# A change to a kernel

A Trainium2 kernel in raw Bass. Each change is traced through the code before it is run; then its result is given, and at the end why.

## The inputs

From the reference program:

~~~python
D_MODEL = 1024
BATCH = 1
SEQ = 256
DEPTH = 1
D_MIX = D_MODEL
ATTN_HEADS = 8
ATTN_HD = 64
ATTN_W = ATTN_HEADS * ATTN_HD
MOBA_BLOCK = 256
MOBA_TOPK = 3
Q_BLOCK = 128
REC_HEADS = 4
REC_DK = 128
REC_DV = 128
REC_W = REC_HEADS * REC_DK
REC_VW = REC_HEADS * REC_DV
REC_CHUNK = 64
PEER_HEADS = 8
PEER_NKEYS = 128
PEER_N = PEER_NKEYS * PEER_NKEYS
PEER_DKEY = 256
PEER_TOPK = 16
PEER_TOKEN_BLOCK = 128
NORM_EPS = 1e-6
IN_WIDTHS = [ATTN_W, ATTN_W, ATTN_W, REC_W, REC_W, REC_VW, REC_VW]
IN_COLS = sum(IN_WIDTHS)
IN_SPLITS = [int(c) for c in np.cumsum(IN_WIDTHS)[:-1]]
DEPTH_2 = 2
CHUNK = 64
HEAD_DIM = 64
CONV_WIDTH = D_MODEL // 2
LRU_WIDTH = D_MODEL // 2
CONV_GROUPS = CONV_WIDTH // HEAD_DIM
LRU_HEADS = LRU_WIDTH // HEAD_DIM
SHORT_CONV_K = 3
LRU_CONV_K = 4
RG_C = 8.0
SB_HEADS = D_MODEL // HEAD_DIM
D_FF = ((8 * D_MODEL // 3 + 255) // 256) * 256
N_MOD = 6
EPS = 1e-6
_drawn_inputs = setup_inputs
def setup_inputs(seed=0):
    out = dict(first_inputs(seed))
    for name, value in second_inputs(seed + 1).items():
        if name != "x":
            out[name + "_2"] = value
    return out
def setup_inputs(seed=0):
    import zlib
    import numpy as np
    out = dict(_drawn_inputs(seed))
    spreads = {}
    factors = {'norm2_g': 4.53,
     'l0_mix_norm_2': 5.714,
     'l0_conv_b_b_2': 64.0,
     'l0_rg_a_b_2': 200.0,
     'l0_rg_x_b_2': 200.0,
     'l0_ffn_norm_2': 43.364,
     'l1_mix_norm_2': 200.0,
     'l1_q_norm_2': 200.0,
     'l1_k_norm_2': 200.0,
     'l1_ffn_norm_2': 53.483}
    for name, (base, spread) in spreads.items():
        noise = np.random.default_rng([zlib.crc32(name.encode()), seed]).standard_normal(out[name].shape)
        drawn = base * np.exp(spread * noise) if base else spread * noise
        out[name] = __import__('jax').numpy.asarray(drawn.astype(out[name].dtype))
    for name, factor in factors.items():
        out[name] = (out[name] * factor).astype(out[name].dtype)
    return out
~~~

## The kernel

This version passes the check below. Parts that the changes do not touch are left out, as marked.

~~~python
from contextlib import ExitStack
import numpy as np
import concourse.bass as bass
from concourse import mybir
F32 = mybir.dt.float32
F32R = mybir.dt.float32r
I32 = mybir.dt.int32
U32 = mybir.dt.uint32
ALU = mybir.AluOpType
ACT = mybir.ActivationFunctionType
AX = mybir.AxisListType
P = 128
# ... lines 13 to 18 left out
PH, NK, TOPK = 8, 128, 16
SLOTS = PH * TOPK
FF = 2816
FU = FF // P
# ... lines 23 to 26 left out
LAYERS = [("inproj", 14), ("outproj", 4), ("peerq", 8), ("ada", 32), ("l0in", 10), ("l0out", 4),
          ("ffn0", FU), ("qkv", 12), ("l1out", 4), ("ffn1", FU)]
UNIT0, UNITS = {}, {}
_at = 0
for _name, _n in LAYERS:
    UNIT0[_name], UNITS[_name] = _at, _n
    _at += _n
UNIT_COLS = {"ada": 3072, "ffn0": 3072, "ffn1": 3072}
# ... lines 35 to 43 stand in the diff
COL = {}
_at = 0
for _name, _n in COLS:
    COL[_name] = (_at, _n)
    _at += _n
NCOLS = _at
LEVELS = [128, 64, 32, 16, 8, 4, 2, 1]
def at_head(i, c):
    return 4 * (i // 2) + i % 2 + 2 * c if i < 4 else (i - 4) + 2 * c
def build(nc, xT, cols_d, w_d, alibi_d, masks_d, ident_d, tri_d, blk_d, sbmask_d, iota_d, subk_d, rg_d,
          u_d, v_d, out):
    with ExitStack() as ctx:
        def sb(name, shape, dt=F32):
# ... lines 57 to 63 stand in the diff
        sq = sb("sq", [P, KT, T])
        rstd = sb("rstd", [P, T])
        lnv = sb("lnv", [P, T])
        cols = sb("cols", [P, NCOLS])
        ones = sb("ones", [P, P])
        ident = sb("ident", [P, P])
        mcol = sb("mcol", [P, 96])
        gain = sb("gain", [P, 4, 8])
        silc = sb("silc", [P, 8])
        small = sb("small", [P, 64])
        S = {}
        ARENA = 32000
        first = ExitStack()
        xn = first.enter_context(nc.sbuf_tensor("xn", [P, KT, T], F32))
        arena = first.enter_context(nc.sbuf_tensor("arena", [P, ARENA], F32))
        def place(base, items, on=arena):
            at, arena = base, on
            for name, shape, *dt in items:
                n = int(np.prod(shape))
                v = arena[:, at:at + n]
                if dt:
                    v = v.bitcast(dt[0])
                if len(shape) == 2:
                    v = v.rearrange("p (a b) -> p a b", b=shape[1])
                elif len(shape) == 3:
                    v = v.rearrange("p (a b c) -> p a b c", b=shape[1], c=shape[2])
                S[name] = v
                at += n
            assert at <= on.shape[1], (at, items[0][0])
            return at
        place(0, [("qf", (4, 256)), ("fT", (4, 256)), ("lf", (4, 256)), ("kk", (4, 256)), ("cum", (4, 256)),
                  ("D0", (4, 256)), ("D1", (4, 256)), ("K0", (4, 256)), ("K1", (4, 256)),
                  ("Q0", (4, 256)), ("Q1", (4, 256)), ("irow", (2, 512)), ("grow", (2, 512)),
                  ("qa", (4, 256)), ("ka", (4, 256)), ("va", (2, 512)), ("STd", (4, 2, 128)), ("ST01", (4, 128)),
# ... lines 98 to 112 stand in the diff
        second = sb("second", [P, 12544])
        for n, shape in [(f"{n}{i}", [P, 256]) for i in (0, 1) for n in ("fh", "fl")] + \
                        [("yh", [P, KT, T]), ("yl", [P, KT, T]), ("xl", [P, KT, T])] + \
                        [(f"{n}{i}", [P, 2048]) for i in (0, 1) for n in ("whi", "wlo")] + \
                        [(f"{n}{i}", [P, 1024]) for i in (0, 1) for n in ("dhi", "dlo")]:
            tensor = sb(n, shape)
            S[n] = tensor[:, :, :] if len(shape) == 3 else tensor[:, :]
        xl = S["xl"]
        place(0, [("rxp", (4, 259)), ("gg", (4, 256)), ("ac", (4, 256)), ("prod", (4, 258)), ("xr", (4, 256)),
# ... lines 122 to 124 left out
        place(0, [(f"{n}{i}", (256,)) for i in (0, 1) for n in ("sg", "fa")], second)
        place(0, [("qT", (8, 256)), ("kT", (8, 256)), ("vrow", (2, 1024))] +
                 [(f"{n}{i}", (384,)) for n in ("az", "ez", "lz", "sp", "lk", "ls", "wz") for i in (0, 1)] +
                 [("tri", (128,)), ("blk", (128,)), ("sbmask", (2, 384))], second)
        place(6144, [("rsh", (8, 512)), ("sqh", (2, 512))], second)
# ... lines 130 to 133 left out
        def col(name, i=0, n=1):
            return cols[:, COL[name][0] + i:COL[name][0] + i + n]
        x_in = sem("x_in")
        const_in = sem("const_in")
        peer_in = sem("peer_in")
        late_in = sem("late_in")
        landed = [sem(f"landed{i}") for i in range(RING)]
        unit_done = sem("unit_done")
        unit_out = [sem(f"unit_out{i}") for i in range(2)]
        ffn_used = sem("ffn_used")
        ffn_silu = sem("ffn_silu")
        bank_full = sem("bank_full")
        norm_sq, norm_sum, norm_rs, norm_out = (sem(n) for n in (
            "norm_sq", "norm_sum", "norm_rs", "norm_out"))
        h_new = sem("h_new")
        dve_seq, act_seq, pool_seq = sem("dve_seq"), sem("act_seq"), sem("pool_seq")
        hg_f, hg_lf, hg_kk, hg_cum, hg_d, hg_e, hg_kq, hg_ps, hg_st = (sem(n) for n in (
            "hg_f", "hg_lf", "hg_kk", "hg_cum", "hg_d", "hg_e", "hg_kq", "hg_ps", "hg_st"))
        rec_o, rec_ss, rec_var, rec_rs, rec_row, rec_t, rec_cat = (sem(n) for n in (
# ... lines 153 to 164 stand in the diff
            "xr_ready", "rg_ps", "rg_sig", "lru_t", "lru_c", "lru_l", "lru_d", "lru_s", "lru_ix", "cat0_ready",
            "ac_ready"))
        cat0_full, cat0_hi, z_lo = sem("cat0_full"), sem("cat0_hi"), sem("z_lo")
        w_hi, w_lo, d_hi, d_lo, x_hi, x_lo, f_full, f_hi, f_lo = (sem(n) for n in (
            "w_hi", "w_lo", "d_hi", "d_lo", "x_hi", "x_lo", "f_full", "f_hi", "f_lo"))
        qk_sq, qk_sum, qk_ln, qk_rs, qk_ready, z_ps, z_ln, z_sp, z_ls, z_lk, z_af, z_arg, z_w, z_wm, z_o, z_out = (sem(n) for n in (
            "qk_sq", "qk_sum", "qk_ln", "qk_rs", "qk_ready", "z_ps", "z_ln", "z_sp", "z_ls", "z_lk", "z_af", "z_arg", "z_w", "z_wm",
            "z_o", "z_out"))
        stored = sem("stored")
        class Order:
            def __init__(self, eng, s):
                self.eng, self.s, self.n = eng, s, 0
            def mark(self, ins):
                ins.then_inc(self.s, 1)
                self.n += 1
                return self.n
            def wait(self, n=None):
                self.eng.wait_ge(self.s, self.n if n is None else n)
        H_MIX, H_PEER, H_F, H_L0, H_FFN0, H_L1, H_FINAL = 4, 8, 16, 24, 32, 40, 48
        def wait_unit_out(eng, g, it=0):
# ... lines 185 to 194 left out
                         if UNIT0[n] + j <= g and (UNIT0[n] + j) % 2 == g % 2)
            eng.wait_ge(unit_out[g % 2], it * 2 + (g // 2 + 1 - joined))
        def down_done(f, j):
            return (FU - 1) * f + j + 1
        def looped(eng, lo, hi, body):
            n = (hi - lo) // 4
            with eng.Fori(0, n) as it:
                for u in range(4):
# ... lines 203 to 208 stand in the diff
        @block.sync
        def _(sp):
            def load(u, g, src, it=0):
                sp.dma_start(ring[:, g % RING, 0:src.shape[-1]], src).then_inc(landed[g % RING], 16)
            def wait_slot(g, it=0):
                b = g - RING
                if b < 0:
                    return
# ... lines 217 to 248 left out
        def _(pool):
# ... lines 250 to 252 left out
            g.dma_start(ident[:, :], ident_d).then_inc(const_in, 16)
# ... lines 254 to 257 left out
            seq.wait()
            pool.wait_ge(hg_f, 4)
            g.tensor_scalar(flat(S["kk"]), flat(S["fT"]), -1.0, 1.0, ALU.mult, ALU.add).then_inc(hg_kk, 1)
            pool.wait_ge(hg_kk, 1)
            for i, b in enumerate(LEVELS):
# ... lines 263 to 270 left out
                        wait_unit_out(pool, g_)
                if i >= 2:
                    pool.wait_ge(hg_ps, i - 1)
                g.tensor_tensor(kd[:, :, 0, :], kk[:, :, 0, :], E[:, :, 0, :], ALU.mult).then_inc(hg_kq, 1)
                g.tensor_tensor(qd[:, :, 1, :], qf[:, :, 1, :], E[:, :, 1, :], ALU.mult).then_inc(hg_kq, 1)
            pool.wait_ge(h_new, H_MIX)
            g.dma_start(S["subk"], subk_d).then_inc(peer_in, 16)
# ... lines 278 to 302 stand in the diff
            seq.mark(g.memset(S["prod"][:, :, 0:2], 0.0))
            pool.wait_ge(rg_sig, 8)
            g.tensor_tensor(flat(S["ix"]), flat(S["iT"]), flat(S["xr"]), ALU.mult).then_inc(lru_ix, 1)
            pool.wait_ge(h_new, H_FFN0)
            g.dma_start(S["tri"], tri_d).then_inc(late_in, 16)
            g.dma_start(S["blk"], blk_d).then_inc(late_in, 16)
            g.dma_start(S["sbmask"], sbmask_d).then_inc(late_in, 16)
            pool.wait_ge(late_in, 64)
            for h in range(SBH):
# ... lines 312 to 314 left out
                g.tensor_tensor(w, w, m, ALU.mult).then_inc(z_wm, 1)
        @block.scalar
        def _(act):
# ... lines 318 to 321 left out
            def norm(n, need_h, xn_free=None, shift=None):
# ... lines 323 to 331 left out
                seq.mark(a.activation(lnv[:, :], NORM[:, 0:T], ACT.Ln, scale=1.0 / D, bias=col("eps")))
                seq.wait()
# ... lines 334 to 357 left out
            a.activation(silc[:, :], col("c", 0, 8), ACT.Silu).then_inc(silc_ready, 1)
# ... lines 359 to 363 left out
            a.activation(small[:, 8:12], small[:, 4:8], ACT.Sigmoid).then_inc(lam_b, 1)
# ... lines 365 to 406 left out
            seq.mark(a.activation(S["osm"][:, 40:48], S["osm"][:, 32:40], ACT.Ln, scale=1.0 / P, bias=col("eps")))
            seq.wait()
            a.activation(S["osm"][:, 48:56], S["osm"][:, 40:48], ACT.Exp, scale=-0.5).then_inc(rec_rs, 1)
            for tt in range(TT):
                act.wait_ge(rec_t, tt + 1)
                for h in range(RH):
                    a.activation(S["cat"][:, 4 + h, tt * P:(tt + 1) * P], bank[4 + tt][:, h * P:(h + 1) * P],
                                 ACT.Copy, scale=col("recg", h)).then_inc(rec_cat, 1)
            norm(1, H_MIX)
            for j in range(8):
                read_unit(UNIT0["peerq"] + j, ACT.Copy, flat(S["qpT"][:, 2 * j:2 * j + 2, :]))
            G0 = UNIT0["ada"]
            def ada_row(j, u, it):
                act.wait_ge(unit_done, it * 4 + (G0 + u + 1))
                if not isinstance(j, int) or j >= 2:
                    act.wait_ge(mcol_ps, it * 4 + (u - 1))
# ... lines 423 to 436 stand in the diff
                a.activation(S["gates"][:, tt, :], S["gates"][:, tt, :], ACT.Exp).then_inc(gate_e, 1)
            act.wait_ge(lam_a, 2)
            seq.mark(a.activation(small[:, 24:28], small[:, 20:24], ACT.Exp, scale=-1.0))
# ... lines 440 to 446 stand in the diff
            norm(2, H_PEER)
            split(SPLIT0)
            split(SPLIT0 + 1)
            norm(3, H_F, UNIT0["ada"], shift=mcol[:, 0:8])
            G0 = UNIT0["l0in"]
            act.wait_ge(h_new, H_F)
            for j in range(2):
# ... lines 454 to 464 left out
            for b in range(8):
                act.wait_ge(rg_ps, b // 2 + 1)
                dst = S["rT"] if b < 4 else S["iT"]
                a.activation(dst[:, b % 4, :], bank[2 + b // 2][:, 256 * (b % 2):256 * (b % 2) + 256], ACT.Sigmoid,
                             bias=col("ba" if b < 4 else "bx", b % 4)).then_inc(rg_sig, 1)
            split(G0 + 8)
            act.wait_ge(rg_sig, 4)
            for b in range(LH):
                a.activation(S["aT"][:, b, :], S["rT"][:, b, :], ACT.Exp, scale=small[:, 36 + b:37 + b]
                             ).then_inc(lru_t, 1)
            for b in range(LH):
                a.activation(S["tT"][:, b, :], S["rT"][:, b, :], ACT.Tanh, scale=small[:, 32 + b:33 + b]
# ... lines 477 to 481 left out
            a.activation(flat(S["l2"]), flat(S["tT"]), ACT.Ln, bias=col("one")).then_inc(lru_l, 1)
# ... lines 483 to 486 left out
            for half, src in enumerate((S["cv"], S["hs"])):
# ... lines 488 to 498 left out
            norm(4, H_L0, UNIT0["ffn0"], shift=mcol[:, 24:32])
            def silu(f):
                G0 = UNIT0[f"ffn{f}"]
                n0 = FU * f
                def hidden(j, u, it):
                    act.wait_ge(unit_done, it * 4 + (G0 + u + 1))
                    if not isinstance(j, int) or j >= 2:
                        act.wait_ge(f_full, it * 4 + (n0 + u - 1))
                    a.activation(S[f"sg{u % 2}"], bank[(G0 + u) % 2][:, 0:256], ACT.Silu).then_inc(ffn_silu, 1)
                    act.wait_ge(f_full, it * 4 + (n0 + u + 1))
                    if not isinstance(j, int) or j >= 2:
# ... lines 510 to 526 left out
            norm(5, H_FFN0, UNIT0["qkv"], shift=mcol[:, 48:56])
            G0 = UNIT0["qkv"]
            def qk_log(i):
                act.wait_ge(qk_sum, i + 1)
                a.activation(S["rsh"][:, i, :], bank[2 + i % 2][:, :], ACT.Ln, scale=1.0 / HD, bias=col("eps")
# ... lines 532 to 549 left out
            def z_first(h):
# ... lines 551 to 553 left out
                seq.wait()
                seq.mark(a.activation(S[f"ez{b}"], S[f"az{b}"], ACT.Exp, scale=-1.0))
                seq.wait()
                if h >= 2:
                    act.wait_ge(z_sp, h - 1)
                a.activation(S[f"lz{b}"], S[f"ez{b}"], ACT.Ln, bias=col("one")).then_inc(z_ln, 1)
# ... lines 560 to 578 left out
            norm(6, H_L1, UNIT0["ffn1"], shift=mcol[:, 72:80])
            silu(1)
        @block.vector
        def _(dve):
            v = nc.vector
            seq = Order(dve, dve_seq)
            def norm(n, gains, dst):
                dve.wait_ge(norm_rs, n + 1)
                for k in range(KT):
                    ins = v.scalar_tensor_tensor(dst[:, k, :], hT[:, k, :], gains[:, k:k + 1], rstd[:, :],
                                                 ALU.mult, ALU.mult)
                    ins.then_inc(h_new if dst is hT else norm_out, 1)
            def norm_split(n, gains, shift):
                dve.wait_ge(norm_sum, n + 1)
                norm(n, gains, sq)
                for k in range(KT):
                    dve.wait_ge(x_hi, 8 * (n - 3) + k + 1)
                    v.scalar_tensor_tensor(r32(xl[:, k, :]), sq[:, k, :], shift[:, k:k + 1], xh[:, k, :],
                                           ALU.add, ALU.subtract).then_inc(x_lo, 1)
            def split(g, it=0):
                dve.wait_ge(w_hi, it * 4 + (g - SPLIT0 + 1))
                v.tensor_tensor(r32(S[f"wlo{g % 2}"]), ring[:, g % RING, 0:2048], S[f"whi{g % 2}"],
                                ALU.subtract).then_inc(w_lo, 1)
            def split_down(f, j, it=0):
                g, n = UNIT0[f"ffn{f}"] + j, FU * f + j
                dve.wait_ge(d_hi, it * 4 + (n + 1))
                v.tensor_tensor(r32(S[f"dlo{j % 2}"]), ring[:, g % RING, 2048:3072], S[f"dhi{j % 2}"],
                                ALU.subtract).then_inc(d_lo, 1)
# ... lines 607 to 613 stand in the diff
            seq.n += 1
            seq.wait()
            v.tensor_tensor(small[:, 20:24], small[:, 16:20], col("lam", 0, 4), ALU.max).then_inc(lam_a, 1)
            norm(0, col("norm1", 0, 8), xn)
            dve.wait_ge(lam_b, 1)
            seq.mark(v.tensor_scalar(small[:, 12:16], small[:, 8:12], -1.0, 1.0, ALU.mult, ALU.add))
            seq.wait()
            wait_unit_out(dve, 2)
            wait_unit_out(dve, 3)
            for h in range(RH):
                v.tensor_scalar(S["fT"][:, h, :], S["fT"][:, h, :], small[:, 12 + h:13 + h], small[:, 8 + h:9 + h],
                                ALU.mult, ALU.add).then_inc(hg_f, 1)
            seq.mark(v.memset(flat(S["D1"]), 1.0))
            seq.wait()
            dve.wait_ge(hg_lf, 1)
            for h in range(RH):
                v.tensor_tensor_scan(S["cum"][:, h, :], S["D1"][:, h, :], S["lf"][:, h, :], 0.0, ALU.mult, ALU.add
# ... lines 631 to 654 left out
            def at_logits(i):
# ... lines 656 to 659 left out
                v.tensor_tensor(S[f"L{b}"], bank[4][:, :], S["alibi"][:, i, :], ALU.add).then_inc(at_l, 1)
# ... lines 661 to 666 left out
                seq.wait()
                v.tensor_scalar(m, m, -1.0, None, ALU.mult).then_inc(at_mx, 1)
            def at_norm(i):
# ... lines 670 to 675 left out
                seq.wait()
                for h in range(nh):
                    p = S[f"P{b}"][:, h * w:(h + 1) * w]
                    v.tensor_scalar(p, p, s[:, h:h + 1], None, ALU.mult).then_inc(at_pn, 1)
# ... lines 680 to 691 left out
            for u in range(4, 14):
# ... lines 693 to 707 left out
                if i == 8:
                    dve.wait_ge(hg_ps, 9)
                    dve.wait_ge(hg_st, 15)
                    for c in range(2):
                        o = S["STd"][:, 2 * c:2 * c + 2, :, :].rearrange("p a b t -> p (a b) t")
                        m = ident[:, :].bitcast(I32).unsqueeze(1).broadcast_to([P, 4, P])
# ... lines 714 to 722 left out
            for tt in range(TT):
                dve.wait_ge(rec_ss, tt + 1)
                v.tensor_reduce(S["osm"][:, 32 + 4 * tt:36 + 4 * tt], S["osq"], AX.X, ALU.add).then_inc(rec_var, 1)
# ... lines 726 to 728 left out
            for tt in range(TT):
                o = S[f"orow{tt}"]
                r = S["osm"][:, 48 + 4 * tt:52 + 4 * tt].unsqueeze(2).broadcast_to([P, RH, P])
                seq.mark(v.tensor_tensor(o, bank[2 + tt][:, :].rearrange("p (h e) -> p h e", h=RH), r, ALU.mult))
                seq.wait()
                v.tensor_tensor(flat(o), flat(o), S["grow"][:, tt, :], ALU.mult).then_inc(rec_row, 1)
            for j in range(4):
                g = UNIT0["outproj"] + j
                dve.wait_ge(unit_done, g + 1)
# ... lines 738 to 748 stand in the diff
                seq.mark(last)
                seq.wait()
                for i in range(n):
                    last = v.match_replace(work[:, i, :], top[:, i, 0:8], vals[:, i, :], -3.0e38)
                    v.max_index(pos[:, i, 0:8], top[:, i, 0:8], vals[:, i, :]) if i < n - 1 else None
                seq.mark(v.max_index(pos[:, n - 1, 0:8], top[:, n - 1, 0:8], vals[:, n - 1, :]))
                seq.wait()
                for i in range(n):
                    last = v.max(top[:, i, 8:16], work[:, i, :])
                seq.mark(last)
                seq.wait()
                for i in range(n):
                    last = v.max_index(pos[:, i, 8:16], top[:, i, 8:16], work[:, i, :])
                return last
            dve.wait_ge(peer_in, 32)
# ... lines 764 to 771 stand in the diff
                in1 = a4[:, :, 1, :].unsqueeze(2).broadcast_to([P, PH, 16, 16])
                seq.mark(v.tensor_tensor(S["cand"].rearrange("p h (i j) -> p h i j", i=16), in0, in1, ALU.add))
                seq.wait()
                seq.mark(top16(S["cand"], S["cand2"], S["sc"], S["pos"], PH))
                seq.wait()
                seq.mark(v.tensor_scalar(S["posa"], flat(S["pos"]), 4, None, ALU.logical_shift_right))
                seq.mark(v.tensor_scalar(S["posb"], flat(S["pos"]), 15, None, ALU.bitwise_and))
                seq.wait()
                seq.mark(v.tensor_copy(S["fa"], S["posa"]))
                seq.mark(v.tensor_copy(S["fb"], S["posb"]))
                seq.wait()
                f4 = S["if16"].rearrange("p (h c) i -> p h c i", c=2)
                oh = S["oh"]
                for c, (f, e) in enumerate(((S["fa"], S["e1"]), (S["fb"], S["e2"]))):
                    seq.mark(v.tensor_tensor(oh, f.unsqueeze(2).broadcast_to([P, SLOTS, 16]),
                                             S["iota"].unsqueeze(1).broadcast_to([P, SLOTS, 16]), ALU.is_equal))
                    seq.wait()
                    oh4 = oh.rearrange("p (h k) i -> p h k i", h=PH)
                    seq.mark(v.tensor_tensor(oh4, oh4, f4[:, :, c, :].unsqueeze(2).broadcast_to([P, PH, 16, 16]),
                                             ALU.mult))
                    seq.wait()
                    seq.mark(v.tensor_reduce(e, oh, AX.X, ALU.add))
                    seq.wait()
                seq.mark(v.scalar_tensor_tensor(S["e1"], S["e1"], float(NK), S["e2"], ALU.mult, ALU.add))
                seq.wait()
                v.tensor_copy(S["idx"][:, tt, :], S["e1"]).then_inc(idx_ready, 1)
# ... lines 798 to 822 stand in the diff
                    seq.mark(v.tensor_reduce(t8, g3, AX.X, ALU.add))
                    seq.wait()
                    seq.mark(v.reciprocal(t8, t8))
                    seq.wait()
                    seq.mark(v.tensor_tensor(g3, g3, t8.unsqueeze(2).broadcast_to([P, PH, 16]), ALU.mult))
                    seq.wait()
                    dve.wait_ge(act_gelu, tt + 1)
# ... lines 830 to 865 stand in the diff
            split(SPLIT0)
            split(SPLIT0 + 1)
            dve.wait_ge(h_new, H_F)
            dve.wait_ge(mcol_ready, 4)
            norm_split(3, gain[:, 0, :], mcol[:, 0:8])
            G0 = UNIT0["l0in"]
            dve.wait_ge(pool_seq, 6)
# ... lines 873 to 876 left out
            for k in range(4):
                for b in range(LH):
                    src = S["rxp"][:, b, k:k + T]
                    w = col("wb", 4 * k + b)
                    if k == 0:
                        ins = v.tensor_scalar(S["xr"][:, b, :], src, w, col("bb", b), ALU.mult, ALU.add)
                    else:
                        ins = v.scalar_tensor_tensor(S["xr"][:, b, :], src, w, S["xr"][:, b, :], ALU.mult, ALU.add)
# ... lines 885 to 888 left out
                if k < 3:
                    seq.wait()
# ... lines 891 to 894 left out
            for j in (6, 7):
# ... lines 896 to 898 left out
                v.tensor_tensor(S["prod"][:, c:c + 2, 2:258],
                                bank[(G0 + j) % 2][:, :].rearrange("p (a t) -> p a t", a=2),
                                S["ac"][:, c:c + 2, :], ALU.mult).then_inc(unit_out[(G0 + j) % 2], 1)
# ... lines 902 to 906 left out
            for k in range(3):
                for b in range(4):
                    src = S["prod"][:, b, k:k + T]
                    w = col("wa", 4 * k + b)
                    if k == 0:
                        ins = v.tensor_scalar(S["cv"][:, b, :], src, w, None, ALU.mult)
                    else:
                        ins = v.scalar_tensor_tensor(S["cv"][:, b, :], src, w, S["cv"][:, b, :], ALU.mult, ALU.add)
                    seq.mark(ins)
                seq.wait()
            dve.wait_ge(lru_l, 2)
            v.tensor_tensor(flat(S["l1"]), flat(S["l1"]), flat(S["l2"]), ALU.subtract).then_inc(lru_d, 1)
            for j in (8, 9):
                dve.wait_ge(unit_done, G0 + j + 1)
                c = 2 * (j - 8)
                v.tensor_tensor(flat(S["cv"][:, c:c + 2, :]), bank[(G0 + j) % 2][:, :],
                                flat(S["cv"][:, c:c + 2, :]), ALU.mult).then_inc(unit_out[(G0 + j) % 2], 1)
# ... lines 924 to 926 left out
            seq.mark(v.tensor_tensor(flat(S["bT"]), flat(S["l1"]), flat(S["ix"]), ALU.mult))
            seq.wait()
            for b in range(LH):
                seq.mark(v.tensor_tensor_scan(S["hs"][:, b, :], S["aT"][:, b, :], S["bT"][:, b, :], 0.0,
                                              ALU.mult, ALU.add))
            seq.wait()
            v.tensor_tensor(flat(S["hs"]), flat(S["hs"]), flat(S["gg"]), ALU.mult).then_inc(cat0_full, 1)
            split(G0 + 11)
            for half, src in enumerate((S["cv"], S["hs"])):
# ... lines 936 to 938 left out
            def gated_residual(name, m0, f):
                for j in range(4):
# ... lines 941 to 945 left out
                    for k in (2 * j, 2 * j + 1):
                        ins = v.scalar_tensor_tensor(hT[:, k, :], bank[g % 2][:, 256 * (k % 2):256 * (k % 2) + 256],
                                                     mcol[:, m0 + k:m0 + k + 1], hT[:, k, :], ALU.mult, ALU.add)
                        ins.then_inc(h_new, 1)
            def swiglu(f, m0):
                G0 = UNIT0[f"ffn{f}"]
                def hidden(j, u, it):
                    fa, fh, fl = (S[f"{n}{u % 2}"] for n in ("fa", "fh", "fl"))
                    dve.wait_ge(ffn_silu, it * 4 + (FU * f + u + 1))
                    if not isinstance(j, int) or j >= 2:
                        dve.wait_ge(f_lo, it * 4 + (FU * f + u - 1))
                    v.tensor_tensor(fa, S[f"sg{u % 2}"], bank[(G0 + u) % 2][:, 256:512], ALU.mult
# ... lines 958 to 974 left out
                for k in range(KT):
                    dve.wait_ge(bank_full, 4 * f + k // 2 + 1)
                    v.scalar_tensor_tensor(hT[:, k, :], bank[2 + k // 2][:, 256 * (k % 2):256 * (k % 2) + 256],
                                           mcol[:, m0 + k:m0 + k + 1], hT[:, k, :], ALU.mult, ALU.add
# ... lines 979 to 981 left out
            norm_split(4, gain[:, 1, :], mcol[:, 24:32])
            swiglu(0, 40)
            dve.wait_ge(h_new, H_FFN0)
            norm_split(5, gain[:, 2, :], mcol[:, 48:56])
# ... lines 986 to 988 left out
            for i in range(8):
                dst = flat((S["qT"] if i < 4 else S["kT"])[:, 2 * (i % 4):2 * (i % 4) + 2, :])
                dve.wait_ge(qk_rs, i + 1)
                v.scalar_tensor_tensor(dst, dst, small[:, 44:45] if i < 4 else col("kn"), S["rsh"][:, i, :],
                                       ALU.mult, ALU.mult).then_inc(qk_ready, 1)
# ... lines 994 to 996 left out
            def z_first(h):
# ... lines 998 to 1000 left out
                v.scalar_tensor_tensor(S[f"sp{b}"], z, 0.0, S[f"lz{b}"], ALU.max, ALU.add).then_inc(z_sp, 1)
# ... lines 1002 to 1005 left out
                v.tensor_tensor(S[f"lk{b}"], S[f"sp{b}"], S["sbmask"][:, 0, :], ALU.mult).then_inc(z_lk, 1)
                v.scalar_tensor_tensor(S[f"ls{b}"], z, 1.0, S[f"sp{b}"], ALU.mult, ALU.subtract).then_inc(z_ls, 1)
            def z_second(h):
# ... lines 1009 to 1011 left out
                v.tensor_tensor(S[f"ls{b}"], S[f"ls{b}"], bank[4 + b][:, 0:384], ALU.add).then_inc(z_arg, 1)
# ... lines 1013 to 1025 left out
            norm_split(6, gain[:, 3, :], mcol[:, 72:80])
            swiglu(1, 88)
        @block.tensor
        def _(pe):
# ... lines 1030 to 1048 left out
            def rows(g, src):
# ... lines 1050 to 1083 left out
            def level(i):
# ... lines 1085 to 1092 left out
                for h in range(RH):
                    if i == 0:
                        ins = t.matmul(bank[2][:, h * P:(h + 1) * P], kd[:, h, 0:P], qd[:, h, P:T],
                                       start=True, stop=True)
                        continue
                    for tt in range(TT):
                        at = (2 * (h % 2) + tt) * P
                        ins = t.matmul(bank[2 + h // 2][:, at:at + P], kd[:, h, tt * P:(tt + 1) * P],
# ... lines 1101 to 1117 left out
            def at_transpose(i):
# ... lines 1119 to 1121 left out
                for c in range(4):
                    ins = t.transpose(bank[5][:, c * P:(c + 1) * P], S[f"P{i % 2}"][:, c * P:(c + 1) * P],
                                      ident[:, :])
# ... lines 1125 to 1140 left out
            for u in range(14):
# ... lines 1142 to 1144 left out
                else:
                    rows(u, xn)
# ... lines 1147 to 1172 left out
            for tt in range(TT):
# ... lines 1174 to 1178 left out
                for h in range(RH):
                    ins = t.transpose(bank[4 + tt][:, h * P:(h + 1) * P], S[f"orow{tt}"][:, h, :], ident[:, :])
# ... lines 1181 to 1190 left out
                unit_start(g)
                features(g, xn, (norm_out, 8) if j == 0 else None)
            for q in range(4):
                tt, b = q // 2, [2, 3, 6, 7][q]
                for k in range(4):
                    ins = t.transpose(bank[b][:, k * P:(k + 1) * P],
                                      xn[:, 4 * (q % 2) + k, tt * P:(tt + 1) * P], ident[:, :])
                ins.then_inc(hn_t, 1)
# ... lines 1199 to 1216 stand in the diff
                pe.wait_ge(landed[g % RING], it * 16 + 16 * (g // RING + 1))
                wait_unit_out(pe, g - 2, it)
                w = ring[:, g % RING, :].rearrange("p (k c) -> p k c", k=KT)
                for k in range(KT):
                    ins = t.matmul(bank[g % 2][0:1, 0:ADA_COLS], silc[:, k:k + 1], w[:, k, :],
                                   start=(k == 0), stop=(k == KT - 1))
                ins.then_inc(unit_done, 1)
# ... lines 1224 to 1231 stand in the diff
            def both(j, u, it):
                ada_unit(j, u, it)
                ada_column(j - 1, u - 1, it)
            looped(pe, 1, 32, both)
            ada_column(31, 31, 0)
# ... lines 1237 to 1245 stand in the diff
            G0 = UNIT0["l0in"]
            for j in range(10):
                split_features(G0 + j, xh, xl, 0 if j == 0 else None)
                if j == 4:
                    pe.wait_ge(late_in, 16)
                    pe.wait_ge(xr_ready, 4)
                    for b in range(8):
                        ins = t.matmul(bank[2 + b // 2][:, 256 * (b % 2):256 * (b % 2) + 256], S["rgw"][:, b, :],
# ... lines 1254 to 1262 left out
            def swiglu(f):
                G0 = UNIT0[f"ffn{f}"]
                def gate_up(j, u, it):
                    g = G0 + u
                    pe.wait_ge(w_lo, it * 4 + (g - SPLIT0 + 1))
                    if isinstance(j, int) and j < 2:
# ... lines 1269 to 1272 left out
                    for b in range(2):
                        for k in range(KT):
                            if isinstance(j, int) and j == 0 and b == 0:
# ... lines 1276 to 1281 left out
                def down(j, u, it):
# ... lines 1283 to 1285 left out
                    first = isinstance(j, int) and j == 0
                    last = isinstance(j, int) and j == FU - 1
# ... lines 1288 to 1374 left out
def layout(I):
# ... lines 1376 to 1390 left out
    c = {"norm1": fm(I["norm1_g"]), "norm2": fm(I["norm2_g"]), "normf": fm(I["normf_g"]),
         "lb": fm(I["rec_lb_logits"]), "recg": fm(I["rec_norm_g"]), "c": fm(I["c_2"]),
         "adab": np.concatenate([fm(I["l0_ada_b_2"]), fm(I["l1_ada_b_2"])], axis=1),
         "mix0": fm(I["l0_mix_norm_2"]), "ffng0": fm(I["l0_ffn_norm_2"]), "mix1": fm(I["l1_mix_norm_2"]),
         "ffng1": fm(I["l1_ffn_norm_2"]), "wa": fm(I["l0_conv_a_w_2"]), "wb": fm(I["l0_conv_b_w_2"]),
# ... lines 1396 to 1404 left out
    for i, n in enumerate(("l0_rg_a_w_2", "l0_rg_x_w_2")):
# ... lines 1406 to 1424 left out
    before = (s < t).astype(np.float32)
# ... lines 1426 to 1445 left out
~~~

## The check

Each version is built for the chip and then run in the instruction-level simulator with its race detector on. The run must end, and the outputs must be finite and agree with the reference within bounds. A version can fail by a data race, a semaphore race, a deadlock, NaN or inf, wrong values, a read of memory that it has not written, or a refusal by the build. The simulator fills memory that was never written with NaN and refuses most reads of bytes that still belong to an earlier tile. The race detector takes semaphore waits and drains, with what follows from them, as order. Queue order serves between TensorE's matmuls and transposes, except in the row-tile case below; on another engine it does not order a compute instruction's write after an earlier compute instruction's read, whatever the distance. It also counts as data races, when nothing orders them, two engines on one PSUM bank and 32-partition quadrant, reads included; two matmuls from different row tiles of one tiling mode into one bank and quadrant; and two Pool instructions in which different Q7 cores both read or both write the same 16 partitions, the cores being counted from each operand's start partition. A wait on an engine's compute instruction covers its earlier compute instructions. Most reads of SBUF or PSUM bytes last written under another tensor's name are refused, padding included.

## Change 1, to the kernel above

~~~diff
--- before.py
+++ after.py
@@ -35,9 +35,9 @@
 RING = 4
 RING_COLS = 3072
 ADA_COLS = 384
-GRING = 8
+GRING = 12
 SPLIT0 = UNIT0["l0in"]
-PRIME = 32
+MCOL_AT = 4 * 512
 COLS = [("norm1", 8), ("norm2", 8), ("normf", 8), ("lb", 8), ("recg", 4), ("c", 8), ("adab", 96),
         ("mix0", 8), ("ffng0", 8), ("mix1", 8), ("ffng1", 8), ("wa", 12), ("wb", 16), ("bb", 4),
         ("ba", 4), ("bx", 4), ("lam", 4), ("qn", 1), ("kn", 1), ("one", 1), ("eps", 1)]
@@ -57,7 +57,10 @@
             return ctx.enter_context(nc.sbuf_tensor(name, shape, dt))
         def sem(name):
             return ctx.enter_context(nc.semaphore(name))
-        bank = [ctx.enter_context(nc.psum_tensor(f"bank{i}", [P, 512], F32)) for i in range(8)]
+        psum = ctx.enter_context(nc.psum_tensor("psum", [P, 8 * 512], F32))
+        bank = [psum[:, 512 * i:512 * i + 512] for i in range(8)]
+        xrow = [psum[:, 1024:2048], psum[:, 3072:4096]]
+        vacc = [psum[:, 1024:2048], psum[:, 2048:3072]]
         NORM = bank[7]
         ring = sb("ring", [P, RING, RING_COLS])
         hT = sb("hT", [P, KT, T])
@@ -98,15 +101,15 @@
                   ("L0", (512,)), ("L1", (512,)), ("P0", (512,)), ("P1", (512,)), ("PT0", (4, 128)), ("PT1", (4, 128)),
                   ("alibi", (6, 512)), ("masks", (7, 128), I32), ("osq", (4, 128)), ("orow0", (4, 128)),
                   ("orow1", (4, 128)), ("osm", (64,)), ("cat", (8, 256))])
-        place(0, [("qpT", (16, 256)), ("hnrow", (2, 1024)), ("rows", (GRING, 1024)), ("junk", (2, 1024)),
+        place(0, [("qpT", (16, 256))])
+        place(0, [("acc", (2, 1024)), ("rows", (GRING, 1024)),
                   ("idx", (2, 128), I32), ("gates", (2, 128)), ("act", (2, 128)), ("gel", (128,)),
-                  ("wts", (2, 128)), ("istage", (2, 16), I32), ("astage", (2, 16)), ("tiny", (64,)),
-                  ("mrow", (2, 384)), ("s", (16, 128)), ("s2", (16, 128)),
+                  ("wts", (2, 128)), ("tiny", (64,)),
+                  ("mrow", (2, 384)), ("s0", (16, 128)), ("s1", (16, 128)), ("s2", (16, 128)),
                   ("v16", (16, 16)), ("i16", (16, 16), U32), ("if16", (16, 16)), ("cand", (8, 256)),
                   ("cand2", (8, 256)), ("sc", (8, 16)), ("pos", (8, 16), U32), ("posa", (128,), U32),
                   ("posb", (128,), U32), ("fa", (128,)), ("fb", (128,)), ("e1", (128,)),
                   ("e2", (128,)), ("subk", (16, 128)), ("iota", (16,))])
-        S["acc"] = arena[:, 0:4096].rearrange("p (a b) -> p a b", b=1024)
         S["oh"] = S["s2"].rearrange("p a b -> p (a b)").rearrange("p (a b) -> p a b", b=16)
         first.close()
         xh = sb("xh", [P, KT, T])
@@ -153,12 +156,11 @@
             "rec_o", "rec_ss", "rec_var", "rec_rs", "rec_row", "rec_t", "rec_cat"))
         at_s, at_l, at_mx, at_p, at_pn, at_t, at_pt, at_o, at_cat = (sem(n) for n in (
             "at_s", "at_l", "at_mx", "at_p", "at_pn", "at_t", "at_pt", "at_o", "at_cat"))
-        hn_t, hn_row, sc_ps, sc_in, sc_used, idx_ready, sc_sub, gate_e, dots_kept, act_gelu, wts_ready, acc_ready, po_t = (
-            sem(n) for n in ("hn_t", "hn_row", "sc_ps", "sc_in", "sc_used", "idx_ready", "sc_sub", "gate_e",
-                             "dots_kept", "act_gelu", "wts_ready", "acc_ready", "po_t"))
+        hn_t, sc_ps, sc_in, idx_ready, sc_sub, gate_e, act_gelu, wts_ready, acc_ready, po_t = (
+            sem(n) for n in ("hn_t", "sc_ps", "sc_in", "idx_ready", "sc_sub", "gate_e",
+                             "act_gelu", "wts_ready", "acc_ready", "po_t"))
         row_in = [sem(f"row_in{i}") for i in range(GRING)]
         rows_used = sem("rows_used")
-        staged, waited = sem("staged"), sem("waited")
         silc_ready, mrow_ready, mcol_ps, mcol_ready, lam_a, lam_b = (sem(n) for n in (
             "silc_ready", "mrow_ready", "mcol_ps", "mcol_ready", "lam_a", "lam_b"))
         xr_ready, rg_ps, rg_sig, lru_t, lru_c, lru_l, lru_d, lru_s, lru_ix, cat0_ready, ac_ready = (sem(n) for n in (
@@ -203,6 +205,7 @@
                     body(it * 4 + (lo + u), lo + u, it)
             for j in range(lo + 4 * n, hi):
                 body(j, j, 0)
+        PO_BANK = [6, 7, 1, 2]
         def flat(ap):
             return ap.rearrange("p a b -> p (a b)")
         block = ctx.enter_context(nc.Block())
@@ -278,25 +281,17 @@
             g.dma_start(S["iota"], iota_d).then_inc(peer_in, 16)
             for ph in range(4):
                 tt, table = ph // 2, (u_d, v_d)[ph % 2]
+                if ph == 0:
+                    pool.wait_ge(sc_ps, 8)
                 if ph % 2 == 0:
                     pool.wait_ge(idx_ready, tt + 1)
-                n0 = ph * SLOTS
-                with pool.Fori(0, SLOTS // 32) as it:
-                    for hh in range(2):
-                        pool.wait_ge(rows_used, it * 32 + (n0 + 16 * hh - 16 + PRIME))
-                        pool.sem_inc(waited, 1)
-                        g.tensor_copy(S["istage"][:, hh, :],
-                                      S["idx"][:, tt, bass.ds(it * 32 + 16 * hh, 16)]).then_inc(staged, 1)
-                        pool.wait_ge(staged, it * 2 + (ph * 8 + hh + 1))
-                        pool.sem_inc(waited, 1)
-                        for j in range(16):
-                            n = n0 + 16 * hh + j
-                            if j % 4 == 0:
-                                pool.wait_ge(rows_used, it * 32 + (n + 4 - GRING + PRIME))
-                                pool.sem_inc(waited, 1)
-                            g.indirect_dma_start(S["rows"][:, n % GRING, :], None, table,
-                                                 bass.IndirectOffsetOnAxis(S["istage"][:, hh, j:j + 1], 0)
-                                                 ).then_inc(row_in[n % GRING], 16)
+                for k in range(SLOTS):
+                    n = ph * SLOTS + k
+                    if n >= GRING and n % 2 == 0:
+                        pool.wait_ge(rows_used, n - GRING + 2)
+                    g.indirect_dma_start(S["rows"][:, n % GRING, :], None, table,
+                                         bass.IndirectOffsetOnAxis(S["idx"][:, tt, k:k + 1], 0)
+                                         ).then_inc(row_in[n % GRING], 16)
             pool.wait_ge(h_new, H_F)
             g.dma_start(S["rgw"], rg_d).then_inc(late_in, 16)
             seq.mark(g.memset(S["rxp"][:, :, 0:3], 0.0))
@@ -423,14 +418,11 @@
                 a.activation(S["mrow"][0:1, u % 2, :], bank[(G0 + u) % 2][0:1, 0:ADA_COLS], ACT.Copy
                              ).then_inc(unit_out[(G0 + u) % 2], 1)
             for q in range(8):
-                if q == 4:
-                    for j in range(4):
-                        ada_row(j, j, 0)
                 act.wait_ge(sc_ps, q + 1)
-                if q == 4:
-                    act.wait_ge(sc_used, 1)
-                a.activation(flat(S["s"][:, 4 * (q % 4):4 * (q % 4) + 4, :]), bank[[4, 5, 2, 3][q % 4]][:, :],
+                a.activation(flat(S[f"s{q // 4}"][:, 4 * (q % 4):4 * (q % 4) + 4, :]), bank[4 + q % 2],
                              ACT.Copy).then_inc(sc_in, 1)
+            for j in range(4):
+                ada_row(j, j, 0)
             looped(act, 4, 32, ada_row)
             for tt in range(TT):
                 act.wait_ge(sc_sub, tt + 1)
@@ -440,7 +432,7 @@
             seq.wait()
             a.activation(small[:, 28:32], small[:, 24:28], ACT.Ln, bias=col("one")).then_inc(lam_b, 1)
             for tt in range(TT):
-                act.wait_ge(dots_kept, 8 * (tt + 1))
+                act.wait_ge(rows_used, SLOTS * (2 * tt + 1))
                 if tt:
                     act.wait_ge(wts_ready, 1)
                 a.activation(S["gel"], S["act"][:, tt, :], ACT.Gelu).then_inc(act_gelu, 1)
@@ -607,7 +599,6 @@
             def read_unit(g, dst):
                 dve.wait_ge(unit_done, g + 1)
                 v.tensor_copy(dst, bank[g % 2][:, :]).then_inc(unit_out[g % 2], 1)
-            v.memset(small[:, 0:4], 0.0).then_inc(rows_used, PRIME)
             dve.wait_ge(x_in, 48)
             v.tensor_tensor(small[:, 4:8], col("lb", 0, 4), col("lb", 4, 4), ALU.subtract).then_inc(lam_a, 1)
             v.tensor_scalar(small[:, 16:20], col("lam", 0, 4), -1.0, None, ALU.mult).then_inc(dve_seq, 1)
@@ -738,11 +729,6 @@
                 h2 = flat(hT[:, 2 * j:2 * j + 2, :])
                 v.tensor_tensor(h2, bank[g % 2][:, :], h2, ALU.add).then_inc(h_new, 1)
             norm(1, col("norm2", 0, 8), xn)
-            for q in range(4):
-                tt, b = q // 2, [2, 3, 6, 7][q]
-                dve.wait_ge(hn_t, q + 1)
-                v.tensor_copy(S["hnrow"][:, tt, 512 * (q % 2):512 * (q % 2) + 512], bank[b][:, :]
-                              ).then_inc(hn_row, 1)
             def top16(vals, work, top, pos, n):
                 for i in range(n):
                     last = v.max(top[:, i, 0:8], vals[:, i, :])
@@ -764,8 +750,8 @@
             for tt in range(TT):
                 dve.wait_ge(sc_in, 4 * tt + 4)
                 v16, i16 = S["v16"], S["i16"]
-                top16(S["s"], S["s2"], v16, i16, 16).then_inc(sc_used, 1)
-                dve.wait_ge(sc_used, tt + 1)
+                seq.mark(top16(S[f"s{tt}"], S["s2"], v16, i16, 16))
+                seq.wait()
                 seq.mark(v.tensor_copy(flat(S["if16"]), flat(i16)))
                 a4 = v16.rearrange("p (h c) i -> p h c i", c=2)
                 in0 = a4[:, :, 0, :].unsqueeze(3).broadcast_to([P, PH, 16, 16])
@@ -798,25 +784,25 @@
                 g3 = S["gates"][:, tt, :].rearrange("p (h k) -> p h k", h=PH)
                 v.tensor_tensor(g3, S["sc"], S["sc"][:, :, 0:1].broadcast_to([P, PH, 16]), ALU.subtract
                                 ).then_inc(sc_sub, 1)
-            for i in range(4):
-                seq.mark(v.memset(S["acc"][:, i, :], 0.0))
-            seq.wait()
+            dve.wait_ge(hn_t, 4)
             for ph in range(4):
-                tt, n0 = ph // 2, ph * SLOTS
+                tt = ph // 2
+                for k in range(SLOTS):
+                    n = ph * SLOTS + k
+                    row = S["rows"][:, n % GRING, :]
+                    dve.wait_ge(row_in[n % GRING], 16 * (n // GRING + 1))
+                    if ph % 2 == 0:
+                        v.tensor_tensor_reduce(row, row, xrow[tt], 1.0, 0.0, ALU.mult, ALU.add,
+                                               S["act"][:, tt, k:k + 1]).then_inc(rows_used, 1)
+                        continue
+                    w = S["wts"][:, tt, k:k + 1]
+                    if k < 2:
+                        v.tensor_scalar(vacc[k], row, w, None, ALU.mult).then_inc(rows_used, 1)
+                    else:
+                        dve.wait_ge(rows_used, n - 1)
+                        v.scalar_tensor_tensor(vacc[k % 2], row, w, vacc[k % 2], ALU.mult, ALU.add
+                                               ).then_inc(rows_used, 1)
                 if ph % 2 == 0:
-                    dve.wait_ge(hn_row, 4)
-                    with dve.Fori(0, SLOTS // 16) as it:
-                        for j in range(16):
-                            n = n0 + j
-                            dve.wait_ge(row_in[n % GRING], it * 32 + 16 * (n // GRING + 1))
-                            dve.wait_ge(rows_used, it * 16 + (n - 1 + PRIME))
-                            v.tensor_tensor_reduce(S["junk"][:, j % 2, :], S["rows"][:, n % GRING, :],
-                                                   S["hnrow"][:, tt, :], 1.0, 0.0, ALU.mult, ALU.add,
-                                                   S["astage"][:, 0, j:j + 1]).then_inc(rows_used, 1)
-                        dve.wait_ge(rows_used, it * 16 + (n0 + 16 + PRIME))
-                        v.tensor_copy(S["act"][:, tt, bass.ds(it * 16, 16)], S["astage"][:, 0, :]
-                                      ).then_inc(dots_kept, 1)
-                        dve.wait_ge(dots_kept, it + (8 * tt + 1))
                     g3 = S["gates"][:, tt, :].rearrange("p (h k) -> p h k", h=PH)
                     dve.wait_ge(gate_e, tt + 1)
                     t8 = S["tiny"][:, 8 * tt:8 * tt + 8]
@@ -830,36 +816,30 @@
                     v.tensor_tensor(S["wts"][:, tt, :], S["gel"], S["gates"][:, tt, :], ALU.mult
                                     ).then_inc(wts_ready, 1)
                     dve.wait_ge(wts_ready, tt + 1)
+                    if ph == 0:
+                        dve.wait_ge(mcol_ps, 32)
+                        seq.mark(v.tensor_tensor(mcol[:, :], psum[:, MCOL_AT:MCOL_AT + 96], col("adab", 0, 96), ALU.add))
+                        seq.wait()
+                        for i, (n, c) in enumerate((("mix0", 8), ("ffng0", 32), ("mix1", 56), ("ffng1", 80))):
+                            v.scalar_tensor_tensor(gain[:, i, :], mcol[:, c:c + 8], 1.0, col(n, 0, 8), ALU.add, ALU.mult
+                                                   ).then_inc(mcol_ready, 1)
                 else:
-                    with dve.Fori(0, SLOTS // 16) as it:
-                        for j in range(16):
-                            n = n0 + j
-                            dve.wait_ge(row_in[n % GRING], it * 32 + 16 * (n // GRING + 1))
-                            dve.wait_ge(rows_used, it * 16 + (n - 1 + PRIME))
-                            acc = S["acc"][:, 2 * tt + j % 2, :]
-                            v.scalar_tensor_tensor(acc, S["rows"][:, n % GRING, :],
-                                                   S["wts"][:, tt, bass.ds(it * 16 + j, 1)], acc,
-                                                   ALU.mult, ALU.add).then_inc(rows_used, 1)
-                    dve.wait_ge(rows_used, n0 + SLOTS + PRIME)
-                    v.tensor_tensor(S["acc"][:, 2 * tt, :], S["acc"][:, 2 * tt, :], S["acc"][:, 2 * tt + 1, :],
-                                    ALU.add).then_inc(acc_ready, 1)
+                    dve.wait_ge(rows_used, SLOTS * (ph + 1))
+                    seq.mark(v.tensor_copy(S["acc"][:, tt, :], vacc[0]))
+                    seq.wait()
+                    v.tensor_tensor(S["acc"][:, tt, :], vacc[1], S["acc"][:, tt, :], ALU.add).then_inc(acc_ready, 1)
+                    dve.wait_ge(acc_ready, tt + 1)
             dve.wait_ge(lam_b, 2)
             seq.mark(v.scalar_tensor_tensor(small[:, 40:44], small[:, 16:20], 0.0, small[:, 28:32], ALU.max, ALU.add))
             seq.wait()
             seq.mark(v.tensor_scalar(small[:, 32:36], small[:, 40:44], 8.0, None, ALU.mult))
             seq.mark(v.tensor_scalar(small[:, 36:40], small[:, 40:44], -8.0, None, ALU.mult))
             seq.mark(v.tensor_scalar(small[:, 44:45], col("qn"), HD ** -0.5, None, ALU.mult))
-            dve.wait_ge(mcol_ps, 32)
-            seq.mark(v.tensor_tensor(mcol[:, :], bank[6][:, 0:96], col("adab", 0, 96), ALU.add))
-            seq.wait()
-            for i, (n, c) in enumerate((("mix0", 8), ("ffng0", 32), ("mix1", 56), ("ffng1", 80))):
-                v.scalar_tensor_tensor(gain[:, i, :], mcol[:, c:c + 8], 1.0, col(n, 0, 8), ALU.add, ALU.mult
-                                       ).then_inc(mcol_ready, 1)
             for q in range(4):
                 tt, half = q // 2, q % 2
                 dve.wait_ge(po_t, q + 1)
                 h4 = hT[:, 4 * half:4 * half + 4, tt * P:(tt + 1) * P]
-                v.tensor_tensor(h4, bank[2 + q][:, :].rearrange("p (k t) -> p k t", k=4), h4, ALU.add
+                v.tensor_tensor(h4, bank[PO_BANK[q]][:, :].rearrange("p (k t) -> p k t", k=4), h4, ALU.add
                                 ).then_inc(h_new, 1)
             dve.wait_ge(h_new, H_PEER)
             norm(2, col("normf", 0, 8), hT)
@@ -1199,18 +1179,16 @@
             wait_unit_out(pe, UNIT0["peerq"] + 6)
             wait_unit_out(pe, UNIT0["peerq"] + 7)
             pe.wait_ge(peer_in, 32)
-            pe.wait_ge(hn_row, 2)
             for q in range(8):
                 tt = q // 4
-                if q >= 4:
-                    pe.wait_ge(sc_in, q - 3)
+                if q >= 2:
+                    pe.wait_ge(sc_in, q - 1)
                 for c in range(4):
                     hc = 4 * (q % 4) + c
-                    ins = t.matmul(bank[[4, 5, 2, 3][q % 4]][:, c * P:(c + 1) * P],
+                    ins = t.matmul(bank[4 + q % 2][:, c * P:(c + 1) * P],
                                    S["qpT"][:, hc, tt * P:(tt + 1) * P], S["subk"][:, hc, :], start=True, stop=True)
                 ins.then_inc(sc_ps, 1)
             pe.wait_ge(silc_ready, 1)
-            pe.wait_ge(hn_row, 4)
             G0 = UNIT0["ada"]
             def ada_unit(j, u, it):
                 g = G0 + u
@@ -1224,8 +1202,8 @@
             def ada_column(j, u, it):
                 wait_unit_out(pe, G0 + u, it)
                 for c in range(3):
-                    at = j * 3 + c
-                    o = bank[6][:, at:at + 1] if isinstance(at, int) else bank[6][:, bass.ds(at, 1)]
+                    at = j * 3 + (c + MCOL_AT)
+                    o = psum[:, at:at + 1] if isinstance(at, int) else psum[:, bass.ds(at, 1)]
                     ins = t.matmul(o, S["mrow"][0:1, u % 2, c * P:(c + 1) * P], ones[0:1, 0:1], start=True, stop=True)
                 ins.then_inc(mcol_ps, 1)
             ada_unit(0, 0, 0)
@@ -1237,9 +1215,11 @@
             for q in range(4):
                 tt, half = q // 2, q % 2
                 pe.wait_ge(acc_ready, tt + 1)
+                if q == 0:
+                    pe.wait_ge(rows_used, 3 * SLOTS)
                 for k in range(4):
                     at = (4 * half + k) * P
-                    ins = t.transpose(bank[2 + q][:, k * P:(k + 1) * P], S["acc"][:, 2 * tt, at:at + P], ident[:, :])
+                    ins = t.transpose(bank[PO_BANK[q]][:, k * P:(k + 1) * P], S["acc"][:, tt, at:at + P], ident[:, :])
                 ins.then_inc(po_t, 1)
             norm(2)
             norm(3)
~~~

### Trace

1. The hunks, in order.
   - Constants: `GRING` 8 to 12, `PRIME` gone, `MCOL_AT = 2048`.
   - PSUM: one [P, 4096] tensor. `bank[i]` become slices, `xrow` is banks 2-3 and 6-7, `vacc` is banks 2-3 and 4-5.
   - Arena: `qpT` now lies under `acc` and `rows`; `s` is split into `s0`, `s1`; `hnrow`, `junk`, `istage`, `astage` are gone.
   - Semaphores: `hn_row`, `sc_used`, `dots_kept`, `staged`, `waited` are gone. `PO_BANK = [6, 7, 1, 2]` is new.
   - Pool: unrolled gathers with offsets straight from `idx`.
   - ACT: scores copied from banks 4/5, ada rows 0-3 after all eight, gelu gated by `rows_used`.
   - DVE: prime memset and hnrow copies gone, `top16` marked on `seq`, dots in place against PSUM, sums in PSUM, mcol work moved into ph 0.
   - PE: scores in banks 4/5, ada columns in bank 4, output transposes into `PO_BANK`.

2. Arena sizes in floats: acc 2048, rows to 14336, idx 14592, gates 14848, act 15104, gel 15232, wts 15488, tiny 15552, mrow 16320, s0 18368, s1 20416, s2 22464, v16/i16/if16 23232, cand 25280, cand2 27328, sc/pos 27584, six of 128 to 28352, subk 30400, iota 30416. This is under 32000, and `ARENA` is unchanged.

3. Do moved buffers hit live first-stage data? The first layout puts `cat` at 26560-28608, so `subk` at 28352 overlaps its end. The Pool load follows `pool.wait_ge(h_new, H_MIX)`. Those four increments come from DVE adds behind `dve.wait_ge(unit_done, g + 1)`, hence after the outproj matmuls that read `cat`. `s0` and `s1` cover va, STd, L, P and PT areas; ACT writes them only after `sc_ps`, which is later PE work. No live reader remains.

4. Can a gather overwrite `qpT` (0-4096) while PE reads it? Slots 0 and 1 are 2048-4096. The gathers sit behind `pool.wait_ge(sc_ps, 8)`, and the eighth increment covers all score matmuls. DVE writes `acc` (0-2048) after `row_in`, which inherits that order.

5. Ring of 12. Gathers n = 0..11 need no wait. At n = 12 Pool waits for `rows_used` 2, so rows 0 and 1 are consumed and slots 0 and 1 are free; n = 13 uses the same wait. At n = 256 it waits for 246, covering rows 244 and 245; at n = 510 for 500, covering 498 and 499. Each slot is therefore free. DVE at n = 12 waits for `row_in[0]` 32, and its increments cannot mix with those of gather 0, already waited for before row 0 was consumed. The last, n = 511, is slot 7, wait 16 * 43. Pool never needs a row that it has not issued, so no cycle forms.

6. `idx` is read by the DMA at `idx[:, tt, k:k+1]`. Pool waits `idx_ready` 1 before ph 0 and 2 before ph 2; ph 1 and ph 3 reuse those. Removing the staging copies also removes the reason for `staged`.

7. Scores. q = 0 and 1 write banks 4 and 5; their former ACT readers (`rec_cat` copies) precede the peerq copies PE waits for through `wait_unit_out`. q = 2 waits `sc_in` 1, so bank 4 has been copied. q = 7 waits 6, so q = 5 has left bank 5. ACT needs no old `sc_used` wait, because tt = 1 goes to `s1`. In `top16` the second call rewrites v16 and i16, whose readers were marked and waited; the `sc` read behind `sc_sub` is covered by later `seq` waits in the next trip.

8. Does `ada_column` write bank 4 before ACT reads score q = 6? Column 0 waits for unit_out of ada unit 0, incremented by an `ada_row` activation issued after all eight score copies. A wait on that instruction covers those copies. Offsets run 2048..2143, all in bank 4; j = 31, c = 2 gives 2143. `start=True` clears bits and not data, as the Trainium skill's PSUM page states, so earlier columns keep their values.

9. Removed `hn_row` waits protected the copies from banks 2, 3, 6, 7. Those banks now receive nothing from PE before the output transposes: scores use 4/5, ada units 0/1, columns 4. DVE waits `hn_t` 4 before ph 0. Bank 7 is also `NORM`, but `norm(2)` on PE follows the transposes and its ACT side needs `H_PEER`.

10. Dots: `tensor_tensor_reduce(row, row, xrow[tt], ...)` has one SBUF and one PSUM tensor input. That respects the single-PSUM-input rule; fp32 keeps the operand aligned, and one DVE access may span banks on trn2. Output equals input 0 exactly, elementwise. The accumulators land in different columns of `act`; ACT reads them after `rows_used` 128 or 384.

11. Does `vacc[0]` overwrite banks 2-3 while ph 0 reads them? DVE queue order would not serve. However DVE waits `act_gelu` 1, whose ACT instruction waited `rows_used` 128, covering every dot. For `vacc[1]` in bank 4, the mcol add waited `mcol_ps` 32 and was followed by `seq.wait()`. Bank 5's score read ended before `sc_in` 8.

12. Sums. k = 0 and 1 initialise with `tensor_scalar`, so no unwritten PSUM is read. At n = 130 the wait is `rows_used` 129, covering n = 128, the last writer of `vacc[0]`. At n = 255 it is 254, covering 253. Outputs are fp32, and only `vacc` is a PSUM input. After 256 the copy waits on `seq`; the final add waits on `acc_ready`, so ph 3 may overwrite both vaccs.

13. Output transposes. q = 0 waits `acc_ready` 1 and `rows_used` 384, so ph 2 has finished reading banks 6-7 before PE writes them. Meanwhile DVE touches only 2-5. q = 2 and 3 wait `acc_ready` 2: bank 2 is read out. Bank 1 was freed by the unit_out wait in `ada_column(31, 31, 0)`. DVE reads matching `PO_BANK[q]`, and later unit matmuls need normalised data that follows these adds.

14. Could moving mcol into ph 0 close a cycle? PE ada needs ACT `ada_row`, and ACT needs only scores, `unit_done` and `mcol_ps`. All of that precedes the gate exponentials, so 32 is reached without a gather. Other engines' absolute waits on `dve_seq`, if any, are in lines left out. The prime memset wrote `small[:, 0:4]`, which no printed line reads. With `PRIME` gone, every printed wait on `rows_used` uses the raw count.

15. Unsettled from print: how the builder treats a register offset over an eight-bank PSUM tensor. The address itself stays in bank 4. No fault was found. The riskiest new access is the PE transpose into banks 6/7 under ph 2's reads, closed by `pe.wait_ge(rows_used, 3 * SLOTS)`; next is the overwrite of banks 2-3, closed by the `act_gelu` wait. The forecast is a pass.

Verdict before the run: it passes the check (chance of passing: 82 in 100).

### Result

The version passed the check. It also gave the right result on a Trainium2 chip.

## Why change 1 passed

A near version failed with a data race:

~~~text
PsumBankConflict: PSUM bank conflict (core 0): Activation READ(psum) and the earlier PE WRITE(psum) both use PSUM bank 0, partitions 0-31, and nothing orders them: the earlier instruction is PE instruction #662 and engine Activation is only synchronized with PE instructions through #659.
Prior Instruction I-6787 :  PE Matmult out=[dt.float32@psum_set:R[PE_tmp_6785][[4096, 128], [1, 1]]] in=[dt.float32@ones_set:[[128, 1], [1, 1]], dt.float32@arena_set+16192:[[32000, 1], [1, 128]]] start_tensor_calc=True stop_tensor_calc=True tile_size=(32, 128) tile_position=(0, 0)  update:S[mcol_ps]++1
[cut]
~~~

From that version to this one:

~~~diff
--- before.py
+++ after.py
@@ -38,5 +38,5 @@
 GRING = 12
 SPLIT0 = UNIT0["l0in"]
-MCOL_AT = 400
+MCOL_AT = 4 * 512
 COLS = [("norm1", 8), ("norm2", 8), ("normf", 8), ("lb", 8), ("recg", 4), ("c", 8), ("adab", 96),
         ("mix0", 8), ("ffng0", 8), ("mix1", 8), ("ffng1", 8), ("wa", 12), ("wb", 16), ("bb", 4),
@@ -817,4 +817,11 @@
                                     ).then_inc(wts_ready, 1)
                     dve.wait_ge(wts_ready, tt + 1)
+                    if ph == 0:
+                        dve.wait_ge(mcol_ps, 32)
+                        seq.mark(v.tensor_tensor(mcol[:, :], psum[:, MCOL_AT:MCOL_AT + 96], col("adab", 0, 96), ALU.add))
+                        seq.wait()
+                        for i, (n, c) in enumerate((("mix0", 8), ("ffng0", 32), ("mix1", 56), ("ffng1", 80))):
+                            v.scalar_tensor_tensor(gain[:, i, :], mcol[:, c:c + 8], 1.0, col(n, 0, 8), ALU.add, ALU.mult
+                                                   ).then_inc(mcol_ready, 1)
                 else:
                     dve.wait_ge(rows_used, SLOTS * (ph + 1))
@@ -829,10 +836,4 @@
             seq.mark(v.tensor_scalar(small[:, 36:40], small[:, 40:44], -8.0, None, ALU.mult))
             seq.mark(v.tensor_scalar(small[:, 44:45], col("qn"), HD ** -0.5, None, ALU.mult))
-            dve.wait_ge(mcol_ps, 32)
-            seq.mark(v.tensor_tensor(mcol[:, :], bank[0][:, MCOL_AT:MCOL_AT + 96], col("adab", 0, 96), ALU.add))
-            seq.wait()
-            for i, (n, c) in enumerate((("mix0", 8), ("ffng0", 32), ("mix1", 56), ("ffng1", 80))):
-                v.scalar_tensor_tensor(gain[:, i, :], mcol[:, c:c + 8], 1.0, col(n, 0, 8), ALU.add, ALU.mult
-                                       ).then_inc(mcol_ready, 1)
             for q in range(4):
                 tt, half = q // 2, q % 2
~~~

The easiest place to break is where PE puts the ada columns. `ada_unit` fills banks 0 and 1 in turn, and `both` issues `ada_unit(j, u, it)` before `ada_column(j - 1, u - 1, it)`. The column's `wait_unit_out` covers ACT's read of unit u-1 only, so ACT may still be reading unit u's row.

The near version had `MCOL_AT = 400`: columns 400 to 495 of bank 0, clear of the row in `0:ADA_COLS` (384) but in the same bank. Its message shows this. The matmul input at arena offset 16192 is `mrow` (15552) + 384 + 256, so u-1 is odd and c = 2; unit u is even and lies in bank 0. ACT reads bank 0 while synchronised with PE only through #659, and the write is #662. The message does not print the ACT instruction; the `ada_row` copy is likely.

`MCOL_AT = 4 * 512` moves the columns to bank 4, which no engine reads during the ada loop once the score copies are done. Bank 4 later becomes `vacc[1]`, so the mcol add moved into `if ph == 0:`, behind `dve.wait_ge(mcol_ps, 32)` and before ph 1.

The deciding rule, two engines on one bank and quadrant even at disjoint columns, comes from the check and the message. The Trainium skill's PSUM page also measures it on trn2 as an error. The near version on a chip: not run.

The trace in hindsight. Steps 8, 9 and 11 decided it: columns in bank 4 (2048 to 2143), ada units in banks 0/1, and the mcol read before `vacc[1]` is written. Recounted: arena end 30416, `cat` 26560 to 28608, waits 246 at n = 256, 500 at n = 510, 16 * 43 at n = 511, 129 at n = 130. Step 15 called the transposes into banks 6/7 the riskiest access; the near run shows that the column bank broke in practice, a pairing that step 9 covers only in passing with "ada units 0/1, columns 4". Step 14 rested on left-out lines for `dve_seq`, and step 15 left open the builder's handling of a register offset in the eight-bank tensor. The pass settles both for this version, the chip run included.

To carry over. When small matmul results are moved to another PSUM bank, check every engine that reads that bank while the writes run, disjoint columns included. Then check that the results are read before the bank's next use.
